# A change to a kernel

A Trainium2 kernel in Tile. Each change is traced through the code before it is run; then its result is given, and at the end why.

## The inputs

From the reference program:

~~~python
D_MODEL = 1024
BATCH = 1
SEQ = 1024
DEPTH = 1
ATTN_HEADS = 4
HEAD_DIM = 64
V_HEAD_DIM = 2 * HEAD_DIM
ATTN_WIDTH = ATTN_HEADS * V_HEAD_DIM
QK_WIDTH = ATTN_HEADS * 2 * HEAD_DIM
ROT_DIM = HEAD_DIM // 4
ROPE_THETA = 500000.0
Q_BLOCK = 128
LAMBDA_INIT_SCALE = 0.1
SSM_WIDTH = D_MODEL // 2
SSM_GROUP = 16
SSM_GROUPS = SSM_WIDTH // SSM_GROUP
SSM_STATE = 64
DT_MIN = 1e-3
DT_MAX = 1e-1
EPS = 1e-6
IN_SIZES = (QK_WIDTH, QK_WIDTH, ATTN_WIDTH, ATTN_WIDTH, SSM_WIDTH, SSM_WIDTH, D_MODEL, D_MODEL)
IN_WIDTH = sum(IN_SIZES)
IN_OFFSETS = tuple(int(o) for o in np.cumsum(IN_SIZES)[:-1])
kernel_name = "hybrid_diffattn_s5_encoder_block"
~~~

The reference program's inputs, by name, type and shape:

~~~text
x: float32 [1, 1024, 1024]
c: float32 [1, 1024]
positions: int32 [1, 1024]
w_ada: float32 [1, 1024, 3072]
b_ada: float32 [1, 3072]
g_pre: float32 [1, 1024]
w_in: float32 [1, 1024, 5120]
lam_qk: float32 [1, 4, 64]
g_subln: float32 [1, 128]
ssm_lam_re: float32 [1, 2, 32, 64]
ssm_lam_im: float32 [1, 2, 32, 64]
ssm_log_dt: float32 [1, 2, 32]
ssm_b_re: float32 [1, 2, 32, 64, 16]
ssm_b_im: float32 [1, 2, 32, 64, 16]
ssm_c_re: float32 [1, 2, 32, 16, 64]
ssm_c_im: float32 [1, 2, 32, 16, 64]
ssm_d: float32 [1, 512]
w_glu: float32 [1, 512, 512]
b_glu: float32 [1, 512]
w_up_attn: float32 [1, 512, 1024]
w_up_ssm: float32 [1, 512, 1024]
w_out: float32 [1, 1024, 1024]
g_final: float32 [1024]
~~~

## The kernel

This version passes the check below. Parts that the changes do not touch are left out, as marked.

~~~python
import math
from collections import deque
from contextlib import ExitStack
import concourse.bass as bass
import concourse.tile as tile
from concourse import mybir
from concourse._compat import with_exitstack
F32 = mybir.dt.float32
F32R = mybir.dt.float32r
I32 = mybir.dt.int32
AF = mybir.ActivationFunctionType
ALU = mybir.AluOpType
AX = mybir.AxisListType
PSUM = bass.MemoryType.PSUM
DRAM = bass.MemoryType.DRAM
P = 128
D = 1024
S = 1024
KD = D // P
T = 8
# ... lines 21 to 30 left out
START = (
    "q0 i q1 a0 q2 v0 s0 q3 s1 t00 a1 g0 q4 t01 e00V g1 v1 t10 e01A t11 g2 q5 s2 s3 w4 t20 a2 e10A v2 t21 "
    "e11A t30 s4 q6 t31 s5 t40 e20A e31V e21A t41 c0 p0 q7 c0 c0 c0 a3 t50 c0 d4 e30A v3 k0 e40A t51 e41A "
    "s6 p1 e50A x0 e51A c1 c1 h00 c1 t60 H0 c1 d5 t61 e60V k1 H1 s7 m0000 x1 e61A t70 L0 W3 h10 t71 X "
# ... lines 35 to 62 left out
):
    nc = tc.nc
    V, A, G, PE, SP = nc.vector, nc.scalar, nc.gpsimd, nc.tensor, nc.sync
    def tt(o, a, b, op, e=None):
        (e or V).tensor_tensor(out=o, in0=a, in1=b, op=op)
    def mul(o, a, b, e=None):
        tt(o, a, b, ALU.mult, e)
    def add(o, a, b, e=None):
# ... lines 71 to 73 left out
    def ts(o, a, s1, s2, op0, op1=None, e=None):
        if op1 is None:
# ... lines 76 to 78 left out
    def stt(o, a, s, b, op0, op1):
        V.scalar_tensor_tensor(out=o, in0=a, scalar=s, in1=b, op0=op0, op1=op1)
    def act(o, i, f, **kw):
        A.activation(out=o, in_=i, func=f, **kw)
    def f32(ap):
        return ap.bitcast(F32)
    def split(hi, lo, src, lo_eng=None):
        act(hi, src, AF.Copy)
        sub(lo, src, f32(hi), lo_eng)
    pp = ctx.enter_context(tc.tile_pool(name="pp", bufs=1, side="left"))
    ps_mm = ctx.enter_context(tc.tile_pool(name="ps_mm", bufs=2, space=PSUM, side="left"))
    dr = ctx.enter_context(tc.tile_pool(name="dr", bufs=1, space=DRAM))
    cst = pp.tile([P, C_W], F32, name="cst")
    ident = cst[:, C_ID:C_ID + P]
    ones = pp.tile([P, 1], F32, name="ones")
    cols = pp.tile([P, 48], F32, name="cols")
    lamc = pp.tile([P, 1], F32, name="lamc")
    silc = pp.tile([P, KD], F32, name="silc")
    CC, CG, CB, CBG, CSUB = 0, 8, 16, 40, 44
# ... lines 98 to 103 left out
    ofd = dr.tile([4, P, S], F32, name="ofd")
    gad = dr.tile([8, P, S], F32, name="gad")
    zad = dr.tile([4, P, S], F32, name="zad")
# ... lines 107 to 114 left out
    for b in range(4):
        plan.append((w0, OU + b * P, 8))
    for b in range(4):
        plan.append((w0, OZS + b * P, 8))
    for b in range(4):
        plan.append((w0, OZA + b * P, 8))
    for m in range(8):
        plan.append((w0, OGS + m * P, 8))
    for m in range(GA1):
        plan.append((w0, OGA + m * P, 8))
    for n in range(2):
        plan.append((w_glu[0], n * 2 * P, 4))
    for m in range(4):
        plan.append((w_up_ssm[0], m * 2 * P, 4))
    for o in (OQ, OK, OV):
        plan.append((w0, o, 8))
    for h in range(1, 4):
        for o in (OQ, OK, OV):
            plan.append((w0, o + h * P, 8))
    for m in range(GA1, 8):
        plan.append((w0, OGA + m * P, 8))
    for m in range(4):
        plan.append((w_up_attn[0], m * 2 * P, 4))
    w_state = {"load": 0, "split": 0, "get": 0, "eng": V}
    w_raw, w_hl = {}, {}
    def w_load(t=None):
# ... lines 141 to 145 left out
        if t is None:
            t = pp.tile([P, 8 * P], F32, tag="wr", bufs=2, name="wr")
        SP.dma_start(out=t[:].rearrange("p (k n) -> p k n", k=k), in_=src[:, c0:c0 + n].rearrange("(k p) n -> p k n", p=P))
        w_raw[i] = t
        w_state["load"] += 1
    def w_split():
        i = w_state["split"]
# ... lines 153 to 155 left out
        h = pp.tile([P, 8 * P], F32R, tag="wh", bufs=2, name="wh")
        l = pp.tile([P, 8 * P], F32R, tag="wl", bufs=2, name="wl")
        split(h, l, r, w_state["eng"])
        k = plan[i][2]
        w_hl[i] = tuple(t[:].rearrange("p (k n) -> p k n", k=k) for t in (h, l))
        w_state["split"] += 1
    def w_get(c0=None):
        i = w_state["get"]
        assert c0 is None or plan[i][1] == c0, (i, plan[i][1], c0)
        while w_state["load"] <= i:
            w_load()
        while w_state["split"] <= i:
# ... lines 168 to 170 left out
    def w_ahead():
        i = w_state["get"]
        while w_state["split"] <= min(i, len(plan) - 1):
            while w_state["load"] <= w_state["split"]:
# ... lines 175 to 180 left out
        for hf in range(2):
# ... lines 182 to 196 left out
    def run_all(g):
        for _ in g:
            pass
    def drive(main, fill):
        budget = 0.0
        for q in main:
            budget += q or 0.1
            while budget > 0:
                w = next(fill, None)
                if w is None:
# ... lines 207 to 212 left out
    def rr_merge(*gs):
        gs = list(gs)
        while gs:
            for g in list(gs):
                if next(g, gs) is gs:
# ... lines 218 to 220 left out
    def rsqrt_gen(pool, ss, n, scale, tg, res):
# ... lines 222 to 225 left out
        res.append(y)
        ts(v, ss, scale, EPS, ALU.mult, ALU.add)
# ... lines 228 to 232 left out
        for _ in range(3):
            mul(t, y, y)
            yield
            stt(t, t, -0.5, v, ALU.mult, ALU.mult)
            yield
            stt(y, t, 1.5, y, ALU.add, ALU.mult)
            yield
    def exp_precise(pool, dst, src, n, tg="ex"):
# ... lines 241 to 251 left out
        stt(r, k, -LN2HI, xc, ALU.mult, ALU.add)
        yield
        stt(r, k, -LN2LO, r, ALU.mult, ALU.add)
# ... lines 255 to 258 left out
        for n, q in enumerate((720, 120, 24, 6, 2, 1)):
            stt(p, p, 1.0 / q, r, ALU.add, ALU.mult)
# ... lines 261 to 269 left out
    def sincos(pool, s, co, th, n):
# ... lines 271 to 274 left out
        for sh in (16, 6, 0):
# ... lines 276 to 280 left out
            for pc in (p1, p2, p3):
                stt(r, k, -pc, src, ALU.mult, ALU.add)
# ... lines 283 to 293 left out
        for q1, q2 in ((-5040, -40320), (120, 720), (-6, -24)):
            stt(s, s, 1.0 / q1, w, ALU.add, ALU.mult)
            stt(co, co, 1.0 / q2, w, ALU.add, ALU.mult)
            yield
        stt(s, s, 1.0, r, ALU.add, ALU.mult)
        stt(co, co, 0.5, w, ALU.add, ALU.mult)
        yield
        for _ in range(2):
            ts(k, co, -1.0, 1.0, ALU.mult, ALU.add)
            stt(co, s, 2.0, s, ALU.mult, ALU.mult)
            yield
            stt(s, s, 2.0, k, ALU.mult, ALU.mult)
# ... lines 306 to 315 left out
    def limit(g, n):
        for _ in range(n):
            if next(g, g) is g:
                return
            yield
    def bc(ap, axis, shape):
        return ap.unsqueeze(axis).to_broadcast(shape)
    def startup():
# ... lines 324 to 326 left out
        xq = tc.alloc_tile_pool(name="xq", bufs=1, side="right")
# ... lines 328 to 342 left out
        def load_x(t):
            xt.append(xq.tile([P, D], F32, tag="x", bufs=T, name="x"))
            SP.dma_start(out=xt[t], in_=xv[t])
        def load_wa(k):
# ... lines 347 to 349 left out
            for a in range(2):
                SP.dma_start(out=w[:, :, a], in_=wav[:, :, a * D + k * P:a * D + k * P + P])
        SP.dma_start(out=cst, in_=cst_in)
# ... lines 353 to 359 left out
        A.dma_start(out=rows[CSUB:CSUB + 1, :], in_=g_subln)
# ... lines 361 to 373 left out
        for q in range(4):
            G.dma_start(out=dd[32 * q:32 * q + 32], in_=dv[q].partition_broadcast(32))
        G.dma_start(out=lq, in_=lam_qk[0].partition_broadcast(P))
# ... lines 377 to 389 left out
            V.tensor_copy(out=pr, in_=pr_.pop("ps")[:, 0:96].rearrange("p (a g) -> p a g", a=3))
# ... lines 391 to 411 left out
        def csq(o_r, o_i, i_r, i_i, t):
            mul(t, i_i, i_i)
            mul(o_r, i_r, i_r)
            stt(o_i, i_r, 2.0, i_i, ALU.mult, ALU.mult)
# ... lines 416 to 430 left out
        def seed(tab, m):
            G.memset(tab[:, 0, 0], 1.0)
            G.memset(tab[:, 1, 0], 0.0)
# ... lines 434 to 437 left out
        def params_b():
            mag, sn, co, lr, li, den = (small[k] for k in ("mag", "sn", "co", "lr", "li", "den"))
            are, aim = sb("are"), sb("aim")
# ... lines 441 to 473 left out
            def e_pow():
                cur = (co, sn)
                t0 = sb("et0")
                for q in range(8):
# ... lines 478 to 480 left out
                    if q >= 2:
                        es.append(nxt)
                    if q == 1:
                        half.append(nxt)
# ... lines 485 to 491 left out
            for _ in rr_merge(coef(), w_tab(), e_pow(), r8_gen()):
# ... lines 493 to 516 left out
            for _ in rr_merge(r_tab(tb), h_tab(tc_), f_gen()):
# ... lines 518 to 520 left out
            mul(dd, dd, bc(cst[:, C_EYE:C_EYE + 16], 1, [P, 8, 16]), G)
            yield
        def put_tabs():
# ... lines 524 to 526 left out
            act(wt[0:64], small["wn"][0:64], AF.Copy)
            act(wt[64:P], small["wn"][64:P, :, ::-1, :], AF.Copy)
            yield 4.0
            for dst, nm in ((rb, "rbn"), (ra, "ran")):
                src = small[nm]
                act(dst[:, 0], src[:, 0], AF.Copy)
                act(dst[0:64, 1], src[0:64, 1], AF.Copy)
                act(dst[64:P, 1], src[64:P, 1], AF.Copy, scale=-1.0)
                yield 0.1
            tabs.update(wt=wt, rb=rb, ra=ra)
        def lam_gen():
# ... lines 538 to 543 left out
            V.tensor_reduce(out=ls, in_=lp, axis=AX.X, op=ALU.add)
# ... lines 545 to 552 left out
        def params_c():
            s2 = s2p[0]
            bn = [s2.tile([32, 2, 1024], F32, tag="bn", bufs=2, name="bn") for _ in range(2)]
            cn = [s2.tile([P, 4, 2, 64], F32, tag="cn", bufs=2, name="cn") for _ in range(2)]
            for i, (bsrc, csrc) in enumerate(((b_re, c_re), (b_im, c_im))):
                SP.dma_start(out=bn[i], in_=bsrc[0].rearrange("d g p h -> g d (p h)"))
                for d in range(2):
                    SP.dma_start(out=cn[i][:, :, d, :], in_=csrc[0, d].rearrange("(t g) h p -> (g h) t p", t=4))
# ... lines 561 to 563 left out
            G.memset(bz, 0.0)
            yield 4.0
            for i in range(2):
# ... lines 567 to 570 left out
                act(bs[:, i], ps[:].rearrange("p (h g) -> p h g", h=16), AF.Copy)
# ... lines 572 to 575 left out
                act(bc_[:, i, :, :, 1], ps[:].rearrange("p (g h) -> p g h", h=16), AF.Copy)
# ... lines 577 to 579 left out
        def params_d():
# ... lines 581 to 591 left out
            for i in range(2):
                for d in range(2):
                    act(bz[64 * d:64 * d + 64, i, :, d, :], bb[64 * d:64 * d + 64, i].rearrange("p h g -> p g h"), AF.Copy,
                        scale=1.0 - 2.0 * i)
# ... lines 596 to 600 left out
        def acc(k):
# ... lines 602 to 607 left out
            else:
                stt(a, w[:, kk], silc[:, kk:kk + 1], a, ALU.mult, ALU.add)
# ... lines 610 to 620 left out
        def h_sc(k):
            ps = hps.pop(k)
            sc = st.tile([P, 2], F32, tag="sc", bufs=3, name="sc")
            b = cols[:, CB + k:CB + k + 9:8]
# ... lines 625 to 629 left out
            ts(sc[:, 1:2], ps[:, 3:4], b[:, 1:2], cols[:, CG + k:CG + k + 1], ALU.add, ALU.mult)
# ... lines 631 to 633 left out
        ss = xq.tile([P, 8], F32, name="ss")
        def sq(t):
            act(junk, xt[t], AF.Square, accum_out=ss[:, t:t + 1])
# ... lines 637 to 639 left out
        def rs_act(sl):
            act(rs[:, sl], ss[:, sl], AF.Sqrt, scale=1.0 / D, bias=eps[:, 0:1])
        def rs_vec(sl):
            y, v, t = rs[:, sl], rv[:, sl], rt[:, sl]
            ts(v, ss[:, sl], 1.0 / D, EPS, ALU.mult, ALU.add)
# ... lines 645 to 648 left out
            stt(t, t, -0.5, v, ALU.mult, ALU.mult)
            yield
            stt(y, t, 1.5, y, ALU.add, ALU.mult)
# ... lines 652 to 654 left out
        def scale(t):
            ts(xt[t], xt[t], rs[:, t:t + 1], None, ALU.mult)
        def turn(t, k4):
# ... lines 658 to 665 left out
        def ev(t, k4, e):
            o, i = xnT[:, k4 * 4:k4 * 4 + 4, t * P:t * P + P], pss.pop((t, k4))[:].rearrange("p (k j) -> p k j", k=4)
            if e is V:
                V.tensor_copy(out=o, in_=i)
            else:
                act(o, i, AF.Copy)
        def w_tile(i, part):
            if i == 2:
                return st.tile([P, 8 * P], F32R, tag="w2" + part, bufs=1, name="w2" + part)
            return pp.tile([P, 8 * P], F32R, tag="w" + part, bufs=2, name="w" + part)
        def w_hi(i):
            wu[i] = [w_tile(i, "h")]
            act(wu[i][0], w_raw[i], AF.Copy)
        def w_lo(i):
            wu[i].append(w_tile(i, "l"))
            sub(wu[i][1], w_raw.pop(i), f32(wu[i][0]))
            if i < 3:
                w_state["split"] = w_state["get"] = max(i + 1, w_state["get"])
            else:
                w_hl[i] = tuple(t[:].rearrange("p (k n) -> p k n", k=8) for t in wu[i])
                w_state["split"] = i + 1
        hid = {}
        def h_hi(k, hf):
# ... lines 689 to 692 left out
            act(hid["hh"][:, k, sl], xnT[:, k, sl], AF.Identity, scale=s[:, 1:2], bias=s[:, 0:1])
# ... lines 694 to 697 left out
        def h_full(k):
            s = hsc.pop(k)
            act(xnT[:, k, :], xnT[:, k, :], AF.Identity, scale=s[:, 1:2], bias=s[:, 0:1])
        def h_lo(k):
            sub(hid["hl"][:, k, :], xnT[:, k, :], f32(hid["hh"][:, k, :]))
        def warm(n):
            ps = last["tp"]
            for _ in range(n):
# ... lines 706 to 716 left out
        ps = tp()
        PE.transpose(ps[:, 0:45], rows, ident[0:45, 0:45])
        V.tensor_copy(out=cols[:, 0:45], in_=ps[:, 0:45])
        sgc = pq.tile([P, KD], F32, name="sgc")
        ts(sgc, cols[:, CC:CC + 8], -1.0, None, ALU.mult)
        ts(cols[:, CB + 8:CB + 16], cols[:, CB + 8:CB + 16], 1.0, None, ALU.add)
        ts(cols[:, CSUB:CSUB + 1], cols[:, CSUB:CSUB + 1], 1.0 - LAM_INIT, None, ALU.mult)
        def silu_c():
            run_all(exp_precise(pq, sgc, sgc, KD, "sx"))
            ts(sgc, sgc, 1.0, None, ALU.add)
            V.reciprocal(out=sgc, in_=sgc)
            mul(silc, cols[:, CC:CC + 8], sgc)
        RG = [slice(0, 2), slice(2, 4), slice(4, 6), slice(6, 8)]
        ENG = {"V": V, "A": A}
        steps = {
            "q": sq, "i": silu_c, "a": lambda g: rs_act(RG[g]), "v": lambda g: run_all(rs_vec(RG[g])), "s": scale, "t": turn,
            "e": lambda t, k4, e: ev(t, k4, ENG[e]), "H": w_hi, "L": w_lo, "p": h_pe, "c": acc, "k": h_k, "x": h_sc, "h": h_hi,
            "f": h_full, "l": h_lo, "m": mm, "w": warm, "d": load_wa, "X": x_done, "W": lambda i: w_load(),
# ... lines 735 to 737 left out
        for s in START.split():
# ... lines 739 to 743 left out
        def u_evac(b):
            t = pp.tile([P, S], F32, tag="stg", bufs=2, name="uT")
            def f(hf, sl, ps):
                tv = t[:].rearrange("p (t j) -> p t j", t=T)[:, 4 - 4 * hf:8 - 4 * hf]
                act(tv[:, ::-1], ps[:].rearrange("p (t j) -> p t j", t=4), AF.Copy)
                if hf == 1:
                    SP.dma_start(out=ud[b * P:b * P + P, :], in_=t)
# ... lines 751 to 756 left out
        def rest():
            w_state["eng"] = V
            sp2.append(tc.alloc_tile_pool(name="sp2", bufs=1, side="right"))
            s2p.append(tc.alloc_tile_pool(name="s2", bufs=1, side="right"))
            pc = params_c()
            yield next(pc)
# ... lines 763 to 768 left out
    def side_angles(rq):
        pi = rq.tile([P, T], I32, name="pi")
        pf = rq.tile([P, T], F32, name="pf")
        SP.dma_start(out=pi, in_=positions[0].rearrange("(j t) -> j t", t=T))
        yield
        V.tensor_copy(out=pf, in_=pi)
        yield
        an = rq.tile([P, T, 8], F32, name="an")
        mul(an, bc(pf[:], 2, [P, T, 8]), bc(cst[:, C_FREQ:C_FREQ + 8], 1, [P, T, 8]))
        sn = rq.tile([P, T * 8], F32, name="sn")
        co = rq.tile([P, T * 8], F32, name="co")
        yield from sincos(rq, sn, co, an[:].rearrange("p t f -> p (t f)"), T * 8)
        rt.update(co=co, sn=sn)
    def ssm_main(t, ye):
        yo = tc.alloc_tile_pool(name="yo", bufs=1, side="right")
        hb = tc.alloc_tile_pool(name="hb", bufs=1, side="right")
        psw = tc.alloc_tile_pool(name="ps_ssm", bufs=1, space=PSUM, side="right")
        wt, rb, ra, bct, bz, dd, r8 = (t[k] for k in ("wt", "rb", "ra", "bc", "bz", "dd", "r8"))
        st_ = {}
        def outer(o_r, o_i, br, bi, wr, wi, tmp):
            mul(o_r, br, wr)
            mul(tmp, bi, wi)
            sub(o_r, o_r, tmp)
            mul(o_i, bi, wr)
            mul(tmp, br, wi)
            add(o_i, o_i, tmp)
        def stage_a(i):
            g = slice(4 * i, 4 * i + 4)
            cb = hb.tile([P, 2, 4, 8, 16, 2], F32, tag="cb", bufs=3, name="cb")
            tv = hb.tile([P, 4, 8, 32], F32, tag="t1", bufs=1, name="tv")
            sc = [P, 4, 8, 32]
            bv = [bc(bct[:, q, g].rearrange("p g h x -> p g (h x)"), 2, sc) for q in range(2)]
            wv = [bc(wt[:, q, :, g].rearrange("p k g -> p g k"), 3, sc) for q in range(2)]
            cf = cb[:].rearrange("p q g t h x -> p q g t (h x)")
            outer(cf[:, 0], cf[:, 1], bv[0], bv[1], wv[0], wv[1], tv)
            st_[i] = dict(cb=cb)
        def stage_rot(i):
            g = slice(4 * i, 4 * i + 4)
            rr = hb.tile([P, 2, 4, 8, 16], F32, tag="rr", bufs=2, name="rr")
            tv = hb.tile([P, 4, 8, 32], F32, tag="t1", bufs=1, name="tv")
            sr = [P, 4, 4, 16]
            rv = [bc(ra[:, q, :, g].rearrange("p k g -> p g k"), 3, sr) for q in range(2)]
            rw = [bc(rb[:, q, :, g].rearrange("p k g -> p g k"), 2, sr) for q in range(2)]
            outer(rr[:, 0, :, 4:8], rr[:, 1, :, 4:8], rv[0], rv[1], rw[0], rw[1], tv[:, :, 0:4, 0:16])
            st_[i]["rr"] = rr
        def stage_r(i):
            d = st_[i]
            rr = d["rr"]
            rt = hb.tile([P, 4, P], F32, tag="rt", bufs=2, name="rt")
            act(rt, bc(r8[:, 4 * i:4 * i + 4], 2, [P, 4, P]), AF.Copy)
            G.memset(rt[0:64, :, 0:1], 0.0)
            G.memset(rt[64:P, :, P - 1:P], 0.0)
            for q in range(2):
                f = rr[:, q].rearrange("p g a b -> p g (a b)")
                act(f[:, :, 0:64][:, :, ::-1], f[:, :, 64:P], AF.Copy, scale=1.0 - 2.0 * q)
            d["rt"] = rt
        def stage_u(i):
            ut = hb.tile([P, 4, P], F32, tag="ut", bufs=2, name="ut")
            for q in range(4):
                r0 = (4 * i + q) * 16
                SP.dma_start(out=ut[:, q, :], in_=ud[r0:r0 + 16, :].rearrange("h (t j) -> t h j", t=T))
            st_[i]["ut"] = ut
        def stage_b(i):
            d = st_[i]
            cb = d["cb"]
            gt = hb.tile([P, 2, 4, P], F32, tag="gt", bufs=1, name="gt")
            for q in range(2):
                ps = psw.tile([P, 512], F32, tag="tp", bufs=2, name="tp")
                for c4 in range(4):
                    PE.transpose(ps[:, c4 * P:c4 * P + P], cb[:, q, c4, :, :, 0].rearrange("p t h -> p (t h)"), ident)
                act(gt[:, q], ps[:].rearrange("p (c q) -> p c q", c=4), AF.Copy)
            d.update(gt=gt)
        def stage_k(i):
            d = st_[i]
            cb = d["cb"]
            kp = psw.tile([P, P], F32, tag="k", bufs=1, name="kp")
            for c4 in range(4):
                for q in range(2):
                    PE.matmul(out=kp[32 * c4:32 * c4 + 32, :],
                              lhsT=bz[:, q, 4 * i + c4].rearrange("p d h -> p (d h)"),
# ... lines 849 to 856 stand in the diff
            m = hb.tile([P, 4, P], F32, tag="m", bufs=2, name="m")
            for c4 in range(4):
                src = kd[i, 32 * c4:32 * c4 + 16, :]
                SP.dma_start(out=m[:, c4, :], in_=toeplitz(src))
            d.update(m=m)
        def toeplitz(src):
            a = src.unsqueeze(0).to_broadcast([8, 16, 240])
            ap = [list(q) for q in a.ap]
            ap[0] = [16, 8]
            ap[2] = [1, P]
            return bass.AP(tensor=src.tensor, offset=src.offset, ap=ap)
        def stage_c(i):
            d = st_[i]
            gt, ut, rr = d["gt"], d["ut"], d["rr"]
            wp = [psw.tile([P, 4, P], F32, tag="w", bufs=2, name="w") for _ in range(2)]
            for q in range(2):
                for c4 in range(4):
                    PE.matmul(out=wp[q][:, c4, :], lhsT=gt[:, q, c4, :], rhs=ut[:, c4, :], start=True, stop=True)
            rre = rr[:, 0].rearrange("p g a b -> p g (a b)")
            rim = rr[:, 1].rearrange("p g a b -> p g (a b)")
            wv = hb.tile([P, 2, 4, P], F32, tag="wv", bufs=1, name="wv")
            t1 = hb.tile([P, 4, P], F32, tag="t1", bufs=1, name="t1")
            mul(wv[:, 0], wp[0], rre)
            mul(t1, wp[1], rim)
            add(wv[:, 0], wv[:, 0], t1)
            mul(wv[:, 1], wp[0], rim)
            mul(t1, wp[1], rre)
            sub(wv[:, 1], wv[:, 1], t1)
            d.update(wv=wv, rre=rre, rim=rim)
        def stage_s(i):
            d = st_[i]
            wv, rt = d["wv"], d["rt"]
            sb = hb.tile([P, 2, 514], F32, tag="sb", bufs=1, name="sb")
            rf = rt[:].rearrange("p g j -> p (g j)")
            for q in range(2):
                wf = wv[:, q].rearrange("p g j -> p (g j)")
                V.tensor_tensor_scan(out=sb[0:64, q, 2:514], data0=rf[0:64], data1=wf[0:64],
                                     initial=0.0, op0=ALU.mult, op1=ALU.add)
                V.tensor_tensor_scan(out=sb[64:P, q, 0:512][:, ::-1], data0=rf[64:P, ::-1], data1=wf[64:P, ::-1],
                                     initial=0.0, op0=ALU.mult, op1=ALU.add)
            sv = sb[:, :, 1:513].rearrange("p q (g j) -> p q g j", g=4)
            V.memset(sv[0:64, :, :, 0:1], 0.0)
            V.memset(sv[64:P, :, :, P - 1:P], 0.0)
            d.update(sv=sv)
        def stage_d(i):
            d = st_.pop(i)
            sv, rre, rim = (d[k] for k in ("sv", "rre", "rim"))
            z = hb.tile([P, 2, 4, P], F32, tag="z", bufs=1, name="z")
            t1 = hb.tile([P, 4, P], F32, tag="t1", bufs=1, name="t1")
            mul(z[:, 0], sv[:, 0], rre)
            mul(t1, sv[:, 1], rim)
            add(z[:, 0], z[:, 0], t1)
            mul(z[:, 1], sv[:, 1], rre)
            mul(t1, sv[:, 0], rim)
            sub(z[:, 1], z[:, 1], t1)
            return d, z
        def stage_e(i, d, z):
            ut, cb, m = d["ut"], d["cb"], d["m"]
            yp = psw.tile([P, 4, P], F32, tag="y", bufs=1, name="yp")
            for c4 in range(4):
                PE.matmul(out=yp[:, c4, :], lhsT=m[:, c4, :], rhs=ut[:, c4, :], start=True, stop=False)
                for q in range(2):
                    PE.matmul(out=yp[:, c4, :], lhsT=cb[:, q, c4, :, :, 1].rearrange("p t h -> p (t h)"),
                              rhs=z[:, q, c4, :], start=False, stop=(q == 1))
            ys = yo.tile([P, 4, P], F32, tag="ys", bufs=2, name="ys")
            act(ys, yp, AF.Copy if i < NH - 1 else AF.Gelu_apprx_tanh)
            for c4 in range(4):
                r0 = (4 * i + c4) * 16
                SP.dma_start(out=yd[r0:r0 + 16, :].rearrange("h (t j) -> t h j", t=T), in_=ys[:, c4, :])
        NH = 8
        w_state["eng"] = V
        ang = side_angles(yep)
        next(ang)
        stage_a(0)
        stage_rot(0)
        stage_u(0)
        yield 8.0
        stage_r(0)
        stage_b(0)
        stage_a(1)
# ... lines 937 to 943 left out
        for i in range(NH):
# ... lines 945 to 958 left out
            if prev is not None:
                stage_e(*prev)
            if i in (3, 5, 7):
                SP.dma_start(out=ye[:, (i - 3) // 2], in_=yd[(i - 3) // 2 * P:(i - 1) // 2 * P, :])
# ... lines 963 to 967 left out
        w_state["eng"] = G
        run_all(ang)
# ... lines 970 to 976 left out
    def side_evac(dst, m, func):
        t = pp.tile([P, S], F32, tag="stg", bufs=2, name="side")
        scale = 0.5 if func == AF.Tanh else 1.0
        def f(hf, sl, ps):
            act(t[:, sl], ps, func, scale=scale)
            if hf == 1:
                SP.dma_start(out=dst[m], in_=t)
# ... lines 984 to 988 left out
    s1_fill = chain(unit(OU + 3 * P, 8, hh, hl, u_evac(3)), lazy_units([(OZS + b * P, zsd, b, AF.Silu) for b in range(4)]
                         + [(OZA + b * P, zad, b, AF.Silu) for b in range(4)]
# ... lines 991 to 999 left out
    def side_prep(rq, ps2):
        xs = rq.tile([P, 2, T, 2, 64], F32, name="xs")
        G.memset(xs[:, 0], 1.0)
        G.memset(xs[:, 1], 0.0)
        wg = {}
        def load_wg(kk):
            if kk < KD:
                wg[kk] = rq.tile([P, D], F32, tag="wg", bufs=4, name="wg")
                SP.dma_start(out=wg[kk], in_=w_ada[0, kk * P:kk * P + P, 2 * D:3 * D])
        bg = rq.tile([1, D], F32, name="bg")
        SP.dma_start(out=bg, in_=b_ada[0, 2 * D:3 * D].unsqueeze(0))
# ... lines 1011 to 1032 left out
        for kk in range(KD):
# ... lines 1034 to 1036 left out
            else:
                stt(acc, w, silc[:, kk:kk + 1], acc, ALU.mult, ALU.add)
            load_wg(kk + 4)
            for _ in range(SB):
                yield
        add(acc[0:1, :], acc[0:1, :], bg)
        for _ in range(SC):
            yield
        gr = rq.tile([1, D], F32, name="gr")
        for hf in range(2):
            ps = ps2.tile([1, 512], F32, tag="tp", bufs=2, name="gp")
            PE.matmul(out=ps, lhsT=ones, rhs=acc[:, hf * 512:hf * 512 + 512], start=True, stop=True)
            act(gr[:, hf * 512:hf * 512 + 512], ps, AF.Copy, scale=0.5)
            yield
        SP.dma_start(out=gd, in_=gr)
    SB, SC = 4, 4
    def s2_main():
# ... lines 1054 to 1058 left out
        def load_g(m):
            if m < 8:
                gts[m] = yp.tile([P, S], F32, tag="gt", bufs=3, name="gt")
                SP.dma_start(out=gts[m], in_=gsd[m])
        yq = tc.alloc_tile_pool(name="yq", bufs=1, side="right")
# ... lines 1064 to 1066 left out
        def load_z(n):
            if n < 4:
                zts[n] = yq.tile([P, S], F32, tag="zt", bufs=2, name="zt")
                SP.dma_start(out=zts[n], in_=zsd[n])
                mul(zts[n], zts[n], ye[:, n] if n < 3 else t, G)
        co = yp.tile([P, T * 8], F32, name="cos")
        sn = yp.tile([P, T * 8], F32, name="sin")
        G.tensor_copy(out=co, in_=rt["co"])
        G.tensor_copy(out=sn, in_=rt["sn"])
        rt.update(co=co, sn=sn)
        t = yq.tile([P, S], F32, name="yt")
        for r in range(2):
            SP.dma_start(out=t[64 * r:64 * r + 64], in_=yd[3 * P + 64 * r:3 * P + 64 * r + 64, :])
# ... lines 1080 to 1084 left out
        for b in range(3):
            split(yh[:, b], yl[:, b], ye[:, b])
            yield 1.5
        act(t[0:64], t[0:64], AF.Gelu_apprx_tanh)
        split(yh[:, 3], yl[:, 3], t)
        w_state["eng"] = V
        yield 1000.0
        def glu_ev(n):
            def ev(hf, sl, ps):
                zt = zts[n]
                sg = yq.tile([P, 512], F32, tag="sg", bufs=2, name="sg")
                act(sg, ps, AF.Sigmoid, bias=cols[:, CBG + n:CBG + n + 1])
                mul(sg, sg, zt[:, sl])
                split(y2h[:, n, sl], y2l[:, n, sl], sg)
# ... lines 1099 to 1113 left out
        def up_ev(m):
            def ev(hf, sl, ps):
                gt = gts[m]
                if hf == 0:
                    pts[m] = yg.tile([P, S], F32, tag="pt", bufs=2, name="pt")
                stt(pts[m][:, sl], gt[:, sl], 1.0, ps, ALU.add, ALU.mult)
# ... lines 1120 to 1123 left out
        w_state["eng"] = G
        for m in range(0, 8, 2):
            for q in unit_pair(m * P, y2h, y2l, [up_ev(m), up_ev(m + 1)]):
                next(prep, None)
                yield q
        run_all(prep)
# ... lines 1130 to 1134 left out
    po = tc.alloc_tile_pool(name="po", bufs=1, side="right")
    p3 = tc.alloc_tile_pool(name="p3", bufs=1, side="right")
    ps3 = tc.alloc_tile_pool(name="ps_3", bufs=1, space=PSUM, side="right")
    heads = {}
# ... lines 1139 to 1143 left out
        while pend:
            pop()
    def skip():
        pass
    def with_pend(g, every):
        for n, q in enumerate(g):
            if q is not None and n % every == 0:
                pop()
            yield q
    def rope_unit(c0, scale, h, finish):
        t = {}
        def ev(hf, sl, ps):
            if hf == 0:
                t["q"] = p3.tile([P, S], F32R, tag="ta", bufs=2, name="rq")
            tq = t["q"]
            lo = tq
            q = f32(tq[:, sl])
            e = V if h == 0 else G
            act(q, ps, AF.Copy, scale=scale)
            def turn():
                sh = p3.tile([P, 512], F32, tag="tb", name="rs")
                V.stream_shuffle(out=sh, in_=q, mask=ROPE_SWAP)
                mul(sh, sh, sinT[:, sl], e)
                mul(q, q, cosT[:, sl], e)
                add(q, q, sh, e)
            def cut():
                if hf == 0:
                    t["h"] = p3.tile([P, S], F32R, tag="tc", name="rh")
                hi = t["h"]
                act(hi[:, sl], q, AF.Copy)
                sub(lo[:, sl], q, f32(hi[:, sl]), e)
            pend.extend([turn, skip, skip, cut])
            if hf == 1:
                pend.append(lambda: finish(t["h"], lo))
        yield from unit(c0, 8, hh, hl, ev)
    def prep_q(h):
        qq = p3.tile([P, 2, S], F32R, tag="qq", bufs=2, name="qq")
        heads.setdefault(h, {})["qq"] = qq
        def finish(hi, lo):
            SP.dma_start(out=f32(qq[0:64, 0]), in_=f32(hi[0:64]))
            SP.dma_start(out=f32(qq[64:P, 0]), in_=f32(lo[0:64]))
            SP.dma_start(out=f32(qq[0:64, 1]), in_=f32(hi[64:P]))
            SP.dma_start(out=f32(qq[64:P, 1]), in_=f32(lo[64:P]))
            heads[h]["q_done"] = True
            if h == 0:
                turn_q(0)
        yield from rope_unit(OQ + h * P, 0.125, h, finish)
    def prep_k(h):
        kk = p3.tile([P, 2, S], F32R, tag="kk", bufs=2, name="kk")
        heads[h].update(kk=kk)
        def finish(hi, lo):
            for cc in range(2):
                for r, t in enumerate((hi, lo)):
                    SP.dma_start(out=f32(kk[64 * r:64 * r + 64, cc]), in_=f32(t[64 * cc:64 * cc + 64]))
        yield from rope_unit(OK + h * P, 1.0, h, finish)
    qb_t = {}
    def turn_q(p):
        h, q = divmod(p, 4)
        if h > 3:
            return
        qq = heads[h]["qq"]
        assert heads[h].get("q_done")
        qb_t[p] = qb = p3.tile([P, 2, 256], F32R, tag="qb", bufs=2, name="qb")
        tok = slice(q * 256, q * 256 + 256)
        for r in range(2):
            SP.dma_start(out=f32(qb[64 * r:64 * r + 64]), in_=f32(qq[64 - 64 * r:P - 64 * r, :, tok]))
    def prep_v(h):
        vt = p3.tile([P, S], F32, tag="tv", name="vt")
        heads[h]["vt"] = vt
        def ev(hf, sl, ps):
            act(vt[:, sl], ps, AF.Copy)
        yield from unit(OV + h * P, 8, hh, hl, ev)
    def make_v(h):
        vt = heads[h].pop("vt")
        vh = p3.tile([P, 8, P], F32R, tag="vh", name="vh")
        vl = p3.tile([P, 8, P], F32R, tag="vl", name="vl")
        for hf in range(2):
            ps = ps3.tile([P, 4, P], F32, tag="tp", bufs=2, name="tp")
            for k in range(4):
                PE.transpose(ps[:, k, :], vt[:, (hf * 4 + k) * P:(hf * 4 + k + 1) * P], ident)
# ... lines 1224 to 1231 stand in the diff
            yield from prep_k(h)
            yield from prep_v(h)
        yield from lazy_units([(OGA + m * P, gad, m, AF.Tanh) for m in range(GA1, 8)])
    e_t, wt_t = {}, {}
    def qk(g):
        h, i = divmod(g, 8)
        H = heads[h]
        if i == 0:
            flush()
            H["zr"] = po.tile([P, 8, 2], F32, tag="zr", bufs=2, name="zr")
        tok = slice(i * P, i * P + P)
        tb = slice(i % 2 * P, i % 2 * P + P)
        nm = p3.tile([P, 2], F32, tag="nm", bufs=2, name="nm")
        zz = p3.tile([P, 2], F32, tag="zz", bufs=2, name="zz")
        es = []
        for cc in range(2):
            sc = ps3.tile([P, S], F32, tag="sc", bufs=2, name="sc")
            for hf in range(2):
                sl = slice(hf * 512, hf * 512 + 512)
                PE.matmul(out=sc[:, sl], lhsT=H["qq"][:, cc, tok], rhs=H["kk"][:, cc, sl], start=True, stop=False)
                PE.matmul(out=sc[:, sl], lhsT=qb_t[g // 2][:, cc, tb], rhs=H["kk"][:, cc, sl], start=False, stop=True)
            V.tensor_reduce(out=nm[:, cc:cc + 1], in_=sc, axis=AX.X, op=ALU.max, negate=True)
            e = p3.tile([P, S], F32, tag="e", bufs=4, name="e")
            act(e, sc, AF.Exp, bias=nm[:, cc:cc + 1], accum_out=zz[:, cc:cc + 1])
            es.append(e)
        e_t[g] = (es, zz)
        if g % 2 == 0:
            turn_q(g // 2 + 1)
    def mix(g):
        h, i = divmod(g, 8)
        es, zz = e_t[g]
        r = heads[h]["zr"][:, i]
        w = p3.tile([P, 1], F32, tag="wm", bufs=2, name="wm")
        V.reciprocal(out=r, in_=zz)
        stt(w, r[:, 1:2], zz[:, 0:1], lamc, ALU.mult, ALU.mult)
        stt(es[0], es[1], w[:, 0:1], es[0], ALU.mult, ALU.add)
        e_t[g] = es[0]
    def transpose_w(g):
        p, s = divmod(g, 2)
        if s == 0:
            wt_t[p] = (p3.tile([P, 8, 256], F32R, tag="wth", name="wth"),
                       p3.tile([P, 8, 256], F32R, tag="wtl", name="wtl"))
        wh, wl = wt_t[p]
        e = e_t.pop(g)
        for hf in range(2):
            ps = ps3.tile([P, 4, P], F32, tag="tp", bufs=2, name="tp")
            for k in range(4):
                kt = hf * 4 + k
                PE.transpose(ps[:, k, :], e[:, kt * P:kt * P + P], ident)
            split(wh[:, hf * 4:hf * 4 + 4, s * P:s * P + P], wl[:, hf * 4:hf * 4 + 4, s * P:s * P + P], ps)
    def pv(p):
        h, q = divmod(p, 4)
        H = heads[h]
        wh, wl = wt_t.pop(p)
        ps = ps_mm.tile([P, 512], F32, tag="mm", name="pv")
        n = 0
        for kt in range(8):
            for a, r in ((H["vh"], wh), (H["vh"], wl), (H["vl"], wh)):
# ... lines 1290 to 1314 stand in the diff
        rs = res[0]
        mul(rs, rs, zr[:, :, 0])
        yield
# ... lines 1318 to 1334 stand in the diff
        flush()
        make_v(0)
        NG = 32
        gens = {}
        def spot(s, g):
            h, i = divmod(g, 8)
            if g < 8:
                return
            if (i, s) == EV["v"] and h < 4:
# ... lines 1344 to 1349 stand in the diff
                next(gens[h])
            if (i, s) == EV["norm"]:
                run_all(gens[h])
            if (i, s) == EV["back"]:
                of = o_back(h - 1)
                SP.dma_start(out=ofd[h - 1], in_=of)
        for g in range(NG + 2):
            fa, fb = (FA, FB) if g < 24 else (LA, LB)
            if g < NG:
                qk(g)
            if 1 <= g <= NG:
                mix(g - 1)
            spot(0, g)
            yield fa
            spot(1, g)
            if g >= 3 and g % 2 == 1:
                pv((g - 3) // 2)
            if 1 <= g <= NG:
                transpose_w(g - 1)
            spot(2, g)
            yield fb / 2
            spot(3, g)
# ... lines 1372 to 1378 stand in the diff
    p2.release()
    op = tc.alloc_tile_pool(name="op", bufs=1, side="right")
    oh = op.tile([P, 4, S], F32R, name="oh")
    ol = op.tile([P, 4, S], F32R, name="ol")
    sgs, pts = {}, {}
    def load_m(m):
        if m < 8:
            sgs[m] = op.tile([P, S], F32, tag="sg", bufs=3, name="sga")
            SP.dma_start(out=sgs[m], in_=gad[m])
# ... lines 1388 to 1403 stand in the diff
    drive(s3_tail(), fill3)
    ps3.release()
    hpq[1].release()
    hpq[0].release()
    mp = tc.alloc_tile_pool(name="mp", bufs=1, side="left")
    ps4 = tc.alloc_tile_pool(name="ps_4", bufs=1, space=PSUM, side="right")
    mh = mp.tile([P, 8, S], F32R, name="mh")
    ml = mp.tile([P, 8, S], F32R, name="ml")
    wq = tc.alloc_tile_pool(name="wq", bufs=1, side="left")
    class Pool4:
        @staticmethod
        def tile(*a, **k):
            k["tag"] = "m4"
            return ps4.tile(*a, bufs=6, **k)
    wv = w_out[0].rearrange("(k p) n -> p k n", p=P)
    ov = out[0].rearrange("(j t) d -> t j d", t=T)
    xv = x[0].rearrange("(j t) d -> t j d", t=T)
    wo = []
    def load_wo(hf, pool):
        woh = pool.tile([P, 8, 512], F32R, name="woh")
        wol = pool.tile([P, 8, 512], F32R, name="wol")
        wo.append((woh, wol))
        raws = {}
        def load(j):
            if j < 4:
                raws[j] = wq.tile([P, 8 * P], F32, tag="wor", bufs=2, name="wor")
                SP.dma_start(out=raws[j][:].rearrange("p (k n) -> p k n", k=2),
                             in_=wv[:, 2 * j:2 * j + 2, hf * 512:hf * 512 + 512])
        load(0)
        load(1)
        for j in range(4):
            yield
            split(woh[:, 2 * j:2 * j + 2].rearrange("p k n -> p (k n)"),
                  wol[:, 2 * j:2 * j + 2].rearrange("p k n -> p (k n)"), raws[j])
            load(j + 2)
    wgen = load_wo(0, wq)
    late = []
    def merge_late():
        if late:
            m, sl = late.pop(0)
            split(mh[:, m, sl], ml[:, m, sl], pts[m][:, sl])
            if sl.start > 0:
                load_m(m + 3)
    def merge_ev(m):
        def ev(hf, sl, ps):
            sg, pt = sgs[m], pts[m]
            stt(sg[:, sl], sg[:, sl], 1.0, ps, ALU.add, ALU.mult)
            add(pt[:, sl], pt[:, sl], sg[:, sl], G if m < 7 else V)
            merge_late()
            late.append((m, sl))
        return ev
    for m in range(3):
        load_m(m)
    w_state["eng"] = V
    for m in range(0, 8, 2):
        for n, _ in enumerate(unit_pair(m * P, oh, ol, [merge_ev(m), merge_ev(m + 1)], Pool4)):
            if m == 0 and n == 12 or m in (2, 4) and n in (2, 10):
                next(wgen, None)
    merge_late()
    run_all(wgen)
    op.release()
    po.release()
    fp = tc.alloc_tile_pool(name="fp", bufs=1, side="right")
    xr = []
    for t in range(T):
        a = fp.tile([P, D], F32, tag="xr", bufs=T, name="xr")
        SP.dma_start(out=a, in_=xv[t])
        xr.append(a)
        if t == 0:
            gate = pp.tile([P, D], F32, tag="wh", bufs=2, name="gate")
            SP.dma_start(out=gate, in_=gd[0].partition_broadcast(P))
            wgen = load_wo(1, fp)
            next(wgen)
    gf = pp.tile([P, D], F32, tag="wl", bufs=2, name="gf")
    SP.dma_start(out=gf, in_=g_final.partition_broadcast(P))
    sq = fp.tile([P, T, 3], F32, name="sq")
    cc = fp.tile([P, T], F32, name="cc")
    xg = pp.tile([P, D], F32, tag="wh", bufs=2, name="xg")
    def part(t, sl, ps, j, mid=None):
        x_t = xr[t][:, sl]
# ... lines 1484 to 1489 left out
        jk = pp.tile([P, D], F32, tag="stg", bufs=2, name="jk")
        act(jk[:, 0:n], x_t, AF.Square, accum_out=sq[:, t, j:j + 1])
    def cut(t, hf, lo, n):
        ps = Pool4.tile([P, 512], F32, name="op")
# ... lines 1494 to 1501 left out
    def inv(t, j):
# ... lines 1503 to 1505 left out
        act(y, sq[:, t, j:j + 1], AF.Sqrt, scale=1.0 / D, bias=cc[:, t:t + 1])
        stt(v, sq[:, t, j:j + 1], 1.0 / D, cc[:, t:t + 1], ALU.mult, ALU.add)
        V.reciprocal(out=y, in_=y)
        mul(u, y, y)
        stt(u, u, -0.5, v, ALU.mult, ALU.mult)
        stt(y, u, 1.5, y, ALU.add, ALU.mult)
        return y[:, 0:1]
    def finish(t, rs):
        stt(xr[t], xr[t], rs, gf, ALU.mult, ALU.mult)
        SP.dma_start(out=ov[t], in_=xr[t])
    for t in range(T):
        part(t, slice(0, 512), cut(t, 0, 0, 512), 0)
        next(wgen, None)
        ts(cc[:, t:t + 1], sq[:, t, 0:1], 1.0 / D, EPS, ALU.mult, ALU.add)
# ... lines 1520 to 1525 left out
    mul(xg[:, 0:512], xr[t][:, 0:512], gf[:, 0:512], G)
    part(t, slice(512, 768), cut(t, 1, 0, 256), 1)
    finish(T - 2, rs)
    part(t, slice(768, D), cut(t, 1, 256, 256), 2,
         lambda: stt(cc[:, t:t + 1], sq[:, t, 1:2], 1.0 / D, cc[:, t:t + 1], ALU.mult, ALU.add))
    mul(xg[:, 512:D], xr[t][:, 512:D], gf[:, 512:D], G)
    rs = inv(t, 2)
    act(xg[:, 0:512], xg[:, 0:512], AF.Copy, scale=rs)
    SP.dma_start(out=ov[t][:, 0:512], in_=xg[:, 0:512])
# ... lines 1535 to 1551 left out
def kernel(**inputs):
# ... lines 1553 to 1560 left out
    for name, a in named:
        arrays[f"in_{name}_dram"] = a
        args.append(nc.dram_tensor(f"in_{name}_dram", a.shape, _mybir.dt.from_np(a.dtype), kind="ExternalInput").ap())
    args.append(nc.dram_tensor("out_0_dram", (1, S, D), F32, kind="ExternalOutput").ap())
# ... lines 1565 to 1569 left out
~~~

## The check

Each version is built for the chip and then run in the instruction-level simulator with its race detector on. The run must end, and the outputs must be finite and agree with the reference within bounds. A version can fail by a data race, a semaphore race, a deadlock, NaN or inf, wrong values, a read of memory that it has not written, or a refusal by the build. The simulator fills memory that was never written with NaN and refuses most reads of bytes that still belong to an earlier tile. Tile gives a tile its slot at its first write; tiles of one tag take their slots in the order in which the code first writes them, while other ready work may be reordered; a deadlock over slots is found when the kernel is built.

## Change 1, to the kernel above

~~~diff
--- before.py
+++ after.py
@@ -849,8 +849,8 @@
                               rhs=cb[:, q, c4, :, :, 1].rearrange("p t h -> p (t h)"), start=(q == 0), stop=(q == 1),
                               tile_position=(0, 32 * c4))
             kf = hb.tile([P, 240], F32, tag="kf", bufs=1, name="kf")
+            act(kf[:, P:240], kp[:, 16:P], AF.Copy)
             V.stream_shuffle(out=kf[:, 0:P], in_=kp, mask=SWAP16)
-            act(kf[:, P:240], kp[:, 16:P], AF.Copy)
             add(kf[:, 112:P], kf[:, 112:P], kp[:, 0:16])
             add(kf[:, 112:P], kf[:, 112:P], dd[:, i])
             SP.dma_start(out=kd[i], in_=kf)
@@ -1224,8 +1224,8 @@
             split(vh[:, hf * 4:hf * 4 + 4], vl[:, hf * 4:hf * 4 + 4], ps)
         heads[h].update(vh=vh, vl=vl)
     def load_za(h):
-        heads[h]["sz"] = po.tile([P, S], F32, tag="sz", name="sz")
-        SP.dma_start(out=heads[h]["sz"], in_=zad[h])
+        heads[h]["of"] = pp.tile([P, S], F32, tag="stg", bufs=2, name="of")
+        SP.dma_start(out=heads[h]["of"], in_=zad[h])
     def s3_fill():
         for h in range(1, 4):
             yield from prep_q(h)
@@ -1290,25 +1290,34 @@
                 PE.matmul(out=ps[:, 0:256], lhsT=a[:, kt, :], rhs=r[:, kt, :], start=(n == 0), stop=(n == 23))
                 n += 1
         if q == 0:
-            H["o"] = po.tile([P, S], F32, tag="o", name="o")
+            H["o"] = po.tile([P, S], F32, tag="o", bufs=2, name="o")
         act(H["o"][:, q * 256:q * 256 + 256], ps[:, 0:256], AF.Copy)
     def o_turn(h):
         H = heads[h]
         o = H["o"]
-        H["on"] = on = pp.tile([P, 8, P], F32, tag="stg", bufs=2, name="on")
+        H["on"] = on = o[:].rearrange("p (t e) -> p t e", t=8)
         for hf in range(2):
             ps = ps3.tile([P, 4, P], F32, tag="tp", bufs=2, name="tp")
             for k in range(4):
                 PE.transpose(ps[:, k, :], o[:, (hf * 4 + k) * P:(hf * 4 + k + 1) * P], ident)
             act(on[:, hf * 4:hf * 4 + 4], ps, AF.Copy)
-    def o_norm(h, e=G):
+    def o_norm(h, e=G, big=None):
         H = heads[h]
         on, zr = H["on"], H["zr"]
         ss = po.tile([P, 8], F32, tag="oss", name="oss")
-        for t in range(8):
-            jk = po.tile([P, P], F32, tag="jk", name="jk")
-            act(jk, on[:, t], AF.Square, scale=zr[:, t, 0:1], accum_out=ss[:, t:t + 1])
-        yield
+        if big is None:
+            for t in range(8):
+                jk = po.tile([P, P], F32, tag="jk", name="jk")
+                act(jk, on[:, t], AF.Square, scale=zr[:, t, 0:1], accum_out=ss[:, t:t + 1])
+            yield
+        else:
+            z2 = po.tile([P, 8], F32, tag="jk", name="z2")
+            for hf in range(2):
+                act(big[:, hf * 512:hf * 512 + 512], H["o"][:, hf * 512:hf * 512 + 512], AF.Square)
+            yield
+            mul(z2, zr[:, :, 0], zr[:, :, 0])
+            V.tensor_reduce(out=ss, in_=big[:].rearrange("p (t e) -> p t e", t=8), axis=AX.X, op=ALU.add)
+            mul(ss, ss, z2)
         res = []
         for _ in rsqrt_gen(po, ss, 8, 1.0 / P, "o", res):
             yield
@@ -1318,17 +1327,16 @@
         mul(on, on, bc(rs[:], 2, [P, 8, P]), e)
     def o_back(h):
         H = heads.pop(h)
-        on, sz = H["on"], H["sz"]
+        on, of = H["on"], H["of"]
         pss = []
         for hf in range(2):
             ps = ps3.tile([P, 512], F32, tag="tp", bufs=2, name="tp")
             for k in range(4):
                 PE.transpose(ps[:, k * P:k * P + P], on[:, hf * 4 + k, :], ident)
             pss.append(ps)
-        of = pp.tile([P, S], F32, tag="stg", bufs=2, name="of")
         for hf, ps in enumerate(pss):
             sl = slice(hf * 512, hf * 512 + 512)
-            stt(of[:, sl], ps, cols[:, CSUB:CSUB + 1], sz[:, sl], ALU.mult, ALU.mult)
+            stt(of[:, sl], ps, cols[:, CSUB:CSUB + 1], of[:, sl], ALU.mult, ALU.mult)
         return of
     def s3_main():
         run_all(with_pend(chain(prep_q(0), prep_k(0), prep_v(0)), 1))
@@ -1344,6 +1352,7 @@
                 make_v(h)
             if (i, s) == EV["turn"]:
                 o_turn(h - 1)
+            if (i, s) == EV["za"]:
                 load_za(h - 1)
             if (i, s) == EV["sq"]:
                 gens[h] = o_norm(h - 1)
@@ -1372,7 +1381,7 @@
             yield fb / 2
     FA, FB = 3.1, 1.0
     LA, LB = 2.45, 1.0
-    EV = {"v": (1, 3), "turn": (2, 3), "sq": (3, 3), "norm": (4, 0), "back": (5, 3)}
+    EV = {"v": (1, 3), "turn": (2, 3), "sq": (3, 3), "norm": (4, 0), "za": (5, 0), "back": (5, 3)}
     fill3 = with_pend(s3_fill(), 2)
     drive(s3_main(), fill3)
     p3.release()
@@ -1388,16 +1397,19 @@
             pts[m] = op.tile([P, S], F32, tag="pt", bufs=3, name="pta")
             SP.dma_start(out=pts[m], in_=pad[m])
     def s3_tail():
-        for h in range(3):
-            t = op.tile([P, S], F32, tag="sg", bufs=3, name="ofl")
-            SP.dma_start(out=t, in_=ofd[h])
-            split(oh[:, h], ol[:, h], t)
         o_turn(3)
         load_za(3)
+        norm = o_norm(3, V, op.tile([P, S], F32, tag="pt", bufs=3, name="sq2"))
+        next(norm)
+        ofl = []
+        for h in range(3):
+            ofl.append(op.tile([P, S], F32, tag="sg", bufs=3, name="ofl"))
+            SP.dma_start(out=ofl[h], in_=ofd[h])
         yield 3.0
-        for _ in o_norm(3, V):
-            pass
-        yield 12.0
+        run_all(norm)
+        for h in range(3):
+            split(oh[:, h], ol[:, h], ofl[h])
+            yield 3.0
         of = o_back(3)
         split(oh[:, 3], ol[:, 3], of)
         yield 1000.0
~~~

### Trace

1. Hunks in order:
   - `stage_k`: the ACT copy into `kf[:, P:240]` now precedes the shuffle into `kf[:, 0:P]`; touches `kf` (tag kf, one slot) and PSUM `kp`.
   - `load_za`: the gate tile leaves `po` tag "sz" for `pp` tag "stg" and is named "of".
   - `pv`: tag "o" gets `bufs=2`.
   - `o_turn`: `on` becomes a view of `o`, so tag "stg" loses that tile.
   - `o_norm`: new `big` branch with `z2` (tag "jk").
   - `o_back`: the result is written over the gate tile `of`.
   - `spot` and `EV`: the gate load moves from (2,3) to (5,0).
   - `s3_tail`: new order, `sq2` on `op` tag "pt", three `ofl` tiles on "sg".

2. `kf`. The ACT copy covers columns 128..239 (112 columns) from `kp[:, 16:P]` (112 columns). The shuffle covers 0..127. Do the adds see finished data? They read and write columns 112..127, which only the shuffle writes, and both are tracked reads and writes of the same tile. The DMA to `kd[i]` reads all 240 columns, which both writers have filled. `kp` is read by ACT and VectorE, and the Trainium skill's PSUM page says two engines on one bank and quadrant collide, reads included. Tile orders same-bank pairs of different engines in either order, so the exchange changes only who goes first. Reuse of the single `kf` slot for `i+1` follows the release, which depends on every accessor, the DMA included. Closed.

3. In-place transpose. `on = o[:].rearrange("p (t e) -> p t e", t=8)`. For hf=0 the four transposes read `o` columns 0..511 into `ps`, then `act(on[:, 0:4], ps, ...)` writes columns 0..511. For hf=1 the transposes read 512..1023, and the copy writes 512..1023. Could the hf=0 copy destroy input of hf=1? The column sets are disjoint. Within one half, the copy reads `ps`, written by all four transposes, so it follows them through a true dependency. Each block is 128x128: value dim by token becomes token by value dim, as before.

4. Lifetime of `o` with two slots. `pv(p)` runs at g = 2p+3. Head 0: p=0..3 at g=3,5,7,9; turned at g=10, squared at g=11, normalised at g=12, read by `o_back` at g=13 spot 3. Head 1 first writes its `o` at p=4, g=11, while head 0's is live: two slots hold both. Head 2 first writes at p=8, g=19, after head 0 was read for the last time at g=13. Head 3 first writes at p=12, g=27; head 1's last read was at g=21. The last `pv(15)` comes at g=33, inside `range(34)`, before `o_turn(3)`. With one slot, head 1's write at g=11 would wait on g=13, but the diff gives two. No cycle.

5. "stg" slots. The gate tile is first written by the SP load at i=5 spot 0 and last read by the store to `ofd`, right after `o_back` at i=5 spot 3. Meanwhile `fb` and `fa` yields let the fill run `side_evac` units, each with a "stg" tile. Can the gate and side tiles wait on each other? Worst case: side k is half evacuated (hf=0 done) in slot A when the load comes. Side k-1 in slot B has already had its store issued, so the load obtains B without any later instruction. Side k finishes at its hf=1 and stores; side k+1 then takes A. Gate tile B needs `on`, PSUM "tp" and VectorE, none dependent on a later side tile. Formerly `on` held one slot over g=10..13 and `of` asked for another at the end; pressure has fallen. In the tail, the gate of head 3 is held over the yields in the same way, with one slot left for sides.

6. `spot` trips. At g=13, h=1, i=5: spot 0 sets `heads[0]["of"]`; spot 3 calls `o_back(0)`, which pops head 0 and reads "of". At g=21 and g=29 the same happens for heads 1 and 2. Head 3 is handled by `s3_tail`. For g=32,33 i is 0,1, so no (5,·) event fires. Every name is set before its read.

7. `o_back` operands. `stt(of[:, sl], ps, cols[...], of[:, sl], ...)`: one tensor from PSUM, one from SBUF, a pointer scalar from SBUF. Is the overwrite safe when input equals output? Source and destination address the same elements exactly, with no shift, and fp32 with two sources has no two-port mode by the Trainium skill's VectorE page. Each element is read before its own write. The PSUM limit of one tensor input holds.

8. New norm branch. `ss` and `z2` are [P,8]. `next(norm)` issues two Squares over `H["o"]`, which after `o_turn(3)` holds the transposed data, covering all 1024 columns of `big`. Then `z2 = zr²`, the reduce over [P,8,128] along X gives [P,8], and `ss = ss*z2`. The old form summed (zr·x)², the same quantity. Magnitude: exponentials are at most 1 and 1024 keys are summed, so squares remain far from fp32 overflow. `z2` shares tag "jk", whose previous tiles ended with head 2; one slot suffices. `ss` is written before rsqrt reads it. ACT accumulates nothing here.

9. Tail buffers. `ofl` takes three "sg" slots of three; `sq2` takes one "pt" of three. Is a fourth "sg" asked for before an `ofl` is freed? `load_m(0..2)` is called after `drive(s3_tail(), fill3)`, later in code than the three splits, which read `ofl` and free it. `sq2` ends at the reduce. `ofd[2]` was stored at g=29, and the load follows through the tracked DRAM tile. All of `oh[:, 0..3]` is written before `unit_pair` reads it.

10. Space. `po` loses "sz" 4096 bytes and gains a second "o" slot of 4096: net zero. "jk" remains at 512 bytes. `op` and `pp` tags keep their size and slot counts. The PSUM tags do not change.

11. API forms. `on` is now an access pattern instead of a tile; `on[:, t]`, `on[:, hf*4:hf*4+4]` and `mul(on, on, ...)` are ordinary slices, like those on `w_hl`. GpSimd's multiply on `on` touches SBUF only. The norm's multiply and the transposes of `o_back` are tracked through tile `o`.

12. Weighing. The riskiest new access is the in-place use of `o` for `on` across heads; it is closed by `bufs=2` with the g=11/13/19 trips, and by equal column halves in `o_turn`. Second is the gate tile on "stg", closed by the free slot of step 5. The fill generator's left-out lines leave a small uncertainty. The forecast is a pass.

Verdict before the run: it passes the check (chance of passing: 92 in 100).

### Result

The version passed the check. It also gave the right result on a Trainium2 chip.

## Why change 1 passed

A near version deadlocked:

~~~text
DeadlockException: Deadlock detected!
Tile o_5003 (needed by I-5004, InstActivation from kernel.py::82) is waiting for a slot of tag 'o' (without tag= or offset=, a tile's tag is its name) of pool 'po' (bufs=1); all of that tag's slots are held by o_4328.
If the tiles on a line above must be live at the same time, raise bufs= for their tag or give some of them another tag.
  line 1572, in kernel: with _tile.TileContext(nc) as tc:
~~~

From that version to this one (the hunks that bear on the fault; 6 others are left out):

~~~diff
--- before.py
+++ after.py
@@ -1291,10 +1291,10 @@
                 n += 1
         if q == 0:
-            H["o"] = po.tile([P, S], F32, tag="o", name="o")
+            H["o"] = po.tile([P, S], F32, tag="o", bufs=2, name="o")
         act(H["o"][:, q * 256:q * 256 + 256], ps[:, 0:256], AF.Copy)
     def o_turn(h):
         H = heads[h]
         o = H["o"]
-        H["on"] = on = pp.tile([P, 8, P], F32, tag="stg", bufs=2, name="on")
+        H["on"] = on = o[:].rearrange("p (t e) -> p t e", t=8)
         for hf in range(2):
             ps = ps3.tile([P, 4, P], F32, tag="tp", bufs=2, name="tp")
@@ -1302,16 +1302,21 @@
                 PE.transpose(ps[:, k, :], o[:, (hf * 4 + k) * P:(hf * 4 + k + 1) * P], ident)
             act(on[:, hf * 4:hf * 4 + 4], ps, AF.Copy)
-    def o_norm(h, e=G):
+    def o_norm(h, e=G, big=None):
         H = heads[h]
         on, zr = H["on"], H["zr"]
         ss = po.tile([P, 8], F32, tag="oss", name="oss")
-        z2 = po.tile([P, 8], F32, tag="jk", name="z2")
-        act(H["o"], on[:].rearrange("p t e -> p (t e)"), AF.Square)
-        yield
-        mul(z2, zr[:, :, 0], zr[:, :, 0])
-        V.tensor_reduce(out=ss, in_=H["o"][:].rearrange("p (t e) -> p t e", t=8), axis=AX.X, op=ALU.add)
-        yield
-        mul(ss, ss, z2)
-        yield
+        if big is None:
+            for t in range(8):
+                jk = po.tile([P, P], F32, tag="jk", name="jk")
+                act(jk, on[:, t], AF.Square, scale=zr[:, t, 0:1], accum_out=ss[:, t:t + 1])
+            yield
+        else:
+            z2 = po.tile([P, 8], F32, tag="jk", name="z2")
+            for hf in range(2):
+                act(big[:, hf * 512:hf * 512 + 512], H["o"][:, hf * 512:hf * 512 + 512], AF.Square)
+            yield
+            mul(z2, zr[:, :, 0], zr[:, :, 0])
+            V.tensor_reduce(out=ss, in_=big[:].rearrange("p (t e) -> p t e", t=8), axis=AX.X, op=ALU.add)
+            mul(ss, ss, z2)
         res = []
         for _ in rsqrt_gen(po, ss, 8, 1.0 / P, "o", res):
~~~

The tightest point is tag "o" of pool `po`. `o_turn` now makes `on` a view of `o`, so head 0's tile lives from `pv(0)` at g=3 to the transposes of `o_back` at g=13. Head 1's first `act(H["o"]...)` comes at g=11, inside that span. `bufs=2` gives both a slot. Head 2 starts at g=19, after head 0 ends at 13; head 3 starts at g=27, after head 1 ends at 21. Two slots suffice.

The near version had `bufs=1` and used `o` past the turn: `act(H["o"], ..., AF.Square)` at g=11, spot 3, and a reduce over `H["o"]` at g=12. Both follow head 1's evacuation in code. The message says just this: an activation needs `o_5003`, while `o_4328` holds the only slot. It names neither the heads nor the rest of the cycle, so heads 0 and 1 are likely. In the kernel before the change, the last use of `o` was `o_turn` at g=10, ahead of g=11, so one slot was enough.

The rule, from the message and the check's text: tiles live together need separate slots of their tag.

The in-place turn itself holds because each half's four transposes read the 512 columns that the following copy overwrites.

The trace in hindsight. Step 4 decided it: its trips at g=11, 13, 19, 21 and 27 recount correctly, and it names the one-slot wait that the near version's message shows, though that version's last use is at g=12. Step 5 rested partly on left-out fill code and on an assumed order of "stg" slot grants; the pass settles that this build finds no deadlock there. The pass and the chip run also settle the doubts over the in-place `stt` and the tail order for this version. Which instructions close the near version's cycle stays unsettled.

To carry over. When a change extends a tile's use, by a view of it or by scratch writes into it, recount its first write and last access against the next tile of the same tag, and compare the overlap with `bufs`.
